# Start-up of the hybrid block reordered: the first projection group interleaved with the x transposes, its weight units staged in slots 8 to 11, and the biases loaded on a second DMA queue

A Trainium2 kernel in raw Bass, reviewed for correctness before it was run.

## The reference

~~~python
import jax, jax.numpy as jnp
from jax import lax
import numpy as np
D_MODEL = 1024
BATCH = 1
SEQ = 1024
DEPTH = 1
ML_WIDTH = D_MODEL // 2
ML_HEADS = 4
ML_HEAD_DIM = ML_WIDTH // ML_HEADS
ML_CHUNK = 128
G_WIDTH = D_MODEL // 4
G_HEADS = 4
G_HEAD_DIM = G_WIDTH // G_HEADS
G_CHUNK = 128
C_WIDTH = D_MODEL // 4
C_GROUPS = 4
CONV_WIDTH = 31
MIX_WIDTH = ML_WIDTH + G_WIDTH + C_WIDTH
P_IN = 4 * ML_WIDTH + 2 * ML_HEADS + 2 * G_WIDTH + 2 * C_WIDTH
N_EXPERTS = 16
N_GROUPS = 4
EXPERTS_PER_GROUP = N_EXPERTS // N_GROUPS
TOP_K = 2
D_EXPERT = D_MODEL // 2
DEEPNORM_ALPHA = (2.0 * DEPTH) ** 0.25
DEEPNORM_BETA = (8.0 * DEPTH) ** -0.25
LN_EPS = 1e-5
kernel_name = "hybrid_mlstm_gmlp_conv_groupmoe_deepnorm"
def layer_norm(x, w, b, eps=LN_EPS):
    xf = x.astype(jnp.float32)
    mu = xf.mean(-1, keepdims=True)
    var = jnp.square(xf - mu).mean(-1, keepdims=True)
    return ((xf - mu) * lax.rsqrt(var + eps) * w.astype(jnp.float32) + b.astype(jnp.float32)).astype(x.dtype)
def mlstm_chunkwise(q, k, v, i_pre, f_pre):
    B_, S_, H_, Dh = q.shape
    L = ML_CHUNK
    NC = S_ // L
    f32 = jnp.float32
    def chunks(t):
        return t.astype(f32).reshape(B_, NC, L, H_, -1).transpose(0, 3, 1, 2, 4)
    q_c = chunks(q)
    k_c = chunks(k) * (Dh ** -0.5)
    v_c = chunks(v)
    logi = i_pre.astype(f32).reshape(B_, NC, L, H_).transpose(0, 3, 1, 2)
    logf = jax.nn.log_sigmoid(f_pre.astype(f32)).reshape(B_, NC, L, H_).transpose(0, 3, 1, 2)
    b = jnp.cumsum(logf, axis=-1)
    g = b[..., -1]
    a = g[..., None] - b + logi
    def step(carry, xs):
        C, n, m = carry
        k_j, v_j, a_j, g_j = xs
        m_new = jnp.maximum(g_j + m, a_j.max(-1))
        w = jnp.exp(a_j - m_new[..., None])
        decay = jnp.exp(g_j + m - m_new)
        C_new = decay[..., None, None] * C + jnp.einsum('bhl,bhld,bhle->bhde', w, k_j, v_j)
        n_new = decay[..., None] * n + jnp.einsum('bhl,bhld->bhd', w, k_j)
        return (C_new, n_new, m_new), (C, n, m)
    init = (jnp.zeros((B_, H_, Dh, Dh), f32), jnp.zeros((B_, H_, Dh), f32), jnp.zeros((B_, H_), f32))
    xs = (jnp.moveaxis(k_c, 2, 0), jnp.moveaxis(v_c, 2, 0), jnp.moveaxis(a, 2, 0), jnp.moveaxis(g, 2, 0))
    _, (C_prev, n_prev, m_prev) = lax.scan(step, init, xs)
    C_prev = jnp.moveaxis(C_prev, 0, 2)
    n_prev = jnp.moveaxis(n_prev, 0, 2)
    m_prev = jnp.moveaxis(m_prev, 0, 2)
    causal = jnp.tril(jnp.ones((L, L), bool))
    log_d = jnp.where(causal, b[..., :, None] - b[..., None, :] + logi[..., None, :], -jnp.inf)
    log_inter = b + m_prev[..., None]
    m_row = jnp.maximum(log_inter, log_d.max(-1))
    p = jnp.einsum('bhcld,bhcsd->bhcls', q_c, k_c) * jnp.exp(log_d - m_row[..., None])
    w_inter = jnp.exp(log_inter - m_row)
    num = jnp.einsum('bhcls,bhcsd->bhcld', p, v_c) + w_inter[..., None] * jnp.einsum('bhcld,bhcde->bhcle', q_c, C_prev)
    den = p.sum(-1) + w_inter * jnp.einsum('bhcld,bhcd->bhcl', q_c, n_prev)
    h = num / jnp.maximum(jnp.abs(den), jnp.exp(-m_row))[..., None]
    return h.transpose(0, 2, 3, 1, 4).reshape(B_, S_, H_ * Dh)
def mixer(x, w_in, b_in, mlstm_norm_w, gmlp_norm_w, gmlp_norm_b, gmlp_ws, gmlp_bs,
          conv_w, conv_b, conv_norm_w, conv_norm_b, w_out):
    B_, S_, _ = x.shape
    proj = x @ w_in + b_in
    sizes = (ML_WIDTH,) * 4 + (ML_HEADS,) * 2 + (G_WIDTH,) * 2 + (C_WIDTH,) * 2
    q, k, v, o, i_pre, f_pre, gu, gv, ca, cb = jnp.split(proj, np.cumsum(sizes)[:-1].tolist(), axis=-1)
    heads = lambda t: t.reshape(B_, S_, ML_HEADS, ML_HEAD_DIM)
    h = mlstm_chunkwise(heads(q), heads(k), heads(v), i_pre, f_pre)
    hh = h.reshape(B_, S_, ML_HEADS, ML_HEAD_DIM)
    mu = hh.mean(-1, keepdims=True)
    var = jnp.square(hh - mu).mean(-1, keepdims=True)
    hh = ((hh - mu) * lax.rsqrt(var + 1e-6)).reshape(B_, S_, ML_WIDTH) * mlstm_norm_w.astype(jnp.float32)
    h_a = (jax.nn.sigmoid(o.astype(jnp.float32)) * hh).astype(x.dtype)
    u = jax.nn.gelu(gu)
    z = layer_norm(jax.nn.gelu(gv), gmlp_norm_w, gmlp_norm_b)
    z = z.reshape(B_, S_ // G_CHUNK, G_CHUNK, G_HEADS, G_HEAD_DIM)
    ws = gmlp_ws * jnp.tril(jnp.ones((G_CHUNK, G_CHUNK), gmlp_ws.dtype))
    z = jnp.einsum('hts,bcshd->bcthd', ws, z) + gmlp_bs.T[:, :, None]
    h_b = u * z.reshape(B_, S_, G_WIDTH)
    c = ca * jax.nn.sigmoid(cb)
    c = lax.conv_general_dilated(c, conv_w[:, None, :], window_strides=(1,),
                                 padding=[(CONV_WIDTH - 1, 0)],
                                 dimension_numbers=('NWC', 'WIO', 'NWC'),
                                 feature_group_count=C_WIDTH) + conv_b
    h_c = jax.nn.silu(layer_norm(c, conv_norm_w, conv_norm_b))
    return jnp.concatenate([h_a, h_b, h_c], axis=-1) @ w_out
def moe(x, router_w, router_b, w_gate, w_up, w_down):
    B_, S_, D_ = x.shape
    xt = x.reshape(B_ * S_, D_)
    s = jax.nn.sigmoid(xt.astype(jnp.float32) @ router_w.astype(jnp.float32))
    sel = s + router_b.astype(jnp.float32)
    gscore = lax.top_k(sel.reshape(-1, N_GROUPS, EXPERTS_PER_GROUP), 2)[0].sum(-1)
    gidx = jnp.argmax(gscore, axis=-1)
    in_group = (jnp.arange(N_EXPERTS) // EXPERTS_PER_GROUP)[None, :] == gidx[:, None]
    _, eidx = lax.top_k(jnp.where(in_group, sel, -jnp.inf), TOP_K)
    gate = jnp.take_along_axis(s, eidx, axis=1)
    gate = gate / gate.sum(-1, keepdims=True)
    combine = (jax.nn.one_hot(eidx, N_EXPERTS, dtype=jnp.float32) * gate[..., None]).sum(1).astype(x.dtype)
    out = jnp.zeros_like(xt)
    for e in range(N_EXPERTS):
        hid = jax.nn.silu(xt @ w_gate[e]) * (xt @ w_up[e])
        out = out + combine[:, e:e + 1] * (hid @ w_down[e])
    return out.reshape(B_, S_, D_)
def setup_inputs(seed: int = 0) -> dict:
    key = jax.random.key(seed)
    ks = jax.random.split(key, 24)
    f32 = jnp.float32
    nrm = lambda k, shape, scale: jax.random.normal(k, shape, f32) * scale
    L = DEPTH
    x = nrm(ks[0], (BATCH, SEQ, D_MODEL), 1.0)
    v_lo = 2 * ML_WIDTH
    w_in = nrm(ks[1], (L, D_MODEL, P_IN), D_MODEL ** -0.5)
    w_in = w_in.at[:, :, v_lo:v_lo + ML_WIDTH].multiply(DEEPNORM_BETA)
    f_lo = 4 * ML_WIDTH + ML_HEADS
    b_in = nrm(ks[2], (L, P_IN), 0.02).at[:, f_lo:f_lo + ML_HEADS].add(jnp.linspace(3.0, 6.0, ML_HEADS))
    mlstm_norm_w = 1.0 + nrm(ks[3], (L, ML_WIDTH), 0.02)
    gmlp_norm_w = 1.0 + nrm(ks[4], (L, G_WIDTH), 0.02)
    gmlp_norm_b = nrm(ks[5], (L, G_WIDTH), 0.02)
    gmlp_ws = nrm(ks[6], (L, G_HEADS, G_CHUNK, G_CHUNK), G_CHUNK ** -0.5)
    gmlp_bs = 1.0 + nrm(ks[7], (L, G_HEADS, G_CHUNK), 0.02)
    conv_w = nrm(ks[8], (L, CONV_WIDTH, C_WIDTH), CONV_WIDTH ** -0.5)
    conv_b = nrm(ks[9], (L, C_WIDTH), 0.02)
    conv_norm_w = 1.0 + nrm(ks[10], (L, C_WIDTH), 0.02)
    conv_norm_b = nrm(ks[11], (L, C_WIDTH), 0.02)
    w_out = nrm(ks[12], (L, MIX_WIDTH, D_MODEL), MIX_WIDTH ** -0.5 * DEEPNORM_BETA)
    ln1_w = 1.0 + nrm(ks[13], (L, D_MODEL), 0.02)
    ln1_b = nrm(ks[14], (L, D_MODEL), 0.02)
    router_w = nrm(ks[15], (D_MODEL, N_EXPERTS), D_MODEL ** -0.5)
    router_b = nrm(ks[16], (N_EXPERTS,), 0.01)
    w_gate = nrm(ks[17], (L, N_EXPERTS, D_MODEL, D_EXPERT), D_MODEL ** -0.5)
    w_up = nrm(ks[18], (L, N_EXPERTS, D_MODEL, D_EXPERT), D_MODEL ** -0.5)
    w_down = nrm(ks[19], (L, N_EXPERTS, D_EXPERT, D_MODEL), D_EXPERT ** -0.5 * DEEPNORM_BETA)
    ln2_w = 1.0 + nrm(ks[20], (L, D_MODEL), 0.02)
    ln2_b = nrm(ks[21], (L, D_MODEL), 0.02)
    return {"x": x, "w_in": w_in, "b_in": b_in, "mlstm_norm_w": mlstm_norm_w,
            "gmlp_norm_w": gmlp_norm_w, "gmlp_norm_b": gmlp_norm_b, "gmlp_ws": gmlp_ws, "gmlp_bs": gmlp_bs,
            "conv_w": conv_w, "conv_b": conv_b, "conv_norm_w": conv_norm_w, "conv_norm_b": conv_norm_b,
            "w_out": w_out, "ln1_w": ln1_w, "ln1_b": ln1_b, "router_w": router_w, "router_b": router_b,
            "w_gate": w_gate, "w_up": w_up, "w_down": w_down, "ln2_w": ln2_w, "ln2_b": ln2_b}
def reference(x, w_in, b_in, mlstm_norm_w, gmlp_norm_w, gmlp_norm_b, gmlp_ws, gmlp_bs,
              conv_w, conv_b, conv_norm_w, conv_norm_b, w_out, ln1_w, ln1_b, router_w, router_b,
              w_gate, w_up, w_down, ln2_w, ln2_b):
    for l in range(DEPTH):
        y = mixer(x, w_in[l], b_in[l], mlstm_norm_w[l], gmlp_norm_w[l], gmlp_norm_b[l], gmlp_ws[l], gmlp_bs[l],
                  conv_w[l], conv_b[l], conv_norm_w[l], conv_norm_b[l], w_out[l])
        x = layer_norm(DEEPNORM_ALPHA * x + y, ln1_w[l], ln1_b[l])
        y = moe(x, router_w, router_b, w_gate[l], w_up[l], w_down[l])
        x = layer_norm(DEEPNORM_ALPHA * x + y, ln2_w[l], ln2_b[l])
    return x
_drawn_inputs = setup_inputs
def setup_inputs(seed=0):
    import zlib
    import numpy as np
    out = dict(_drawn_inputs(seed))
    spreads = {}
    factors = {'mlstm_norm_w': 4.084,
     'gmlp_norm_w': 8.0,
     'gmlp_norm_b': 5.277,
     'gmlp_bs': 8.0,
     'conv_b': 2.928,
     'conv_norm_w': 4.363,
     'conv_norm_b': 4.345,
     'ln2_w': 2.952,
     'ln2_b': 2.749}
    for name, (base, spread) in spreads.items():
        noise = np.random.default_rng([zlib.crc32(name.encode()), seed]).standard_normal(out[name].shape)
        drawn = base * np.exp(spread * noise) if base else spread * noise
        out[name] = __import__('jax').numpy.asarray(drawn.astype(out[name].dtype))
    for name, factor in factors.items():
        out[name] = (out[name] * factor).astype(out[name].dtype)
    return out
~~~

## The kernel before

This version passed the check below.

Parts that the change does not touch are left out, as marked.

~~~python
from contextlib import ExitStack
import concourse.bass as bass
import numpy as np
from concourse import mybir
F32 = mybir.dt.float32
F32R = mybir.dt.float32r
I32 = mybir.dt.int32
BF16 = mybir.dt.bfloat16
ALU = mybir.AluOpType
AF = mybir.ActivationFunctionType
AX = mybir.AxisListType
P = 128
D = 1024
SEQ = 1024
KC = D // P
T = SEQ // P
HEADS = 4
DH = 128
MLW = HEADS * DH
GW = 256
GHD = GW // HEADS
CW = 256
TAPS = 31
NE = 16
NG = 4
EG = NE // NG
DE = 512
FC = DE // P
ALPHA = 2.0 ** 0.25
LN_EPS = 1e-5
ML_EPS = 1e-6
KSCALE = DH ** -0.5
GELU_IN = HEADS * 2
NEG = -1.0e30
TILES_MAX = (2 * SEQ + NE * (P - 1)) // P
SMALL = 1136
UNITS = 12
C_Q, C_K, C_V, C_O, C_GATE = 0, MLW, 2 * MLW, 3 * MLW, 4 * MLW
C_GU = C_GATE + 2 * HEADS
C_GV = C_GU + GW
C_CA = C_GV + GW
C_CB = C_CA + CW
GROUPS = [(C_GATE, 2 * HEADS + GW), (C_GV, GW), (C_CA, 2 * CW), (C_Q, MLW), (C_K, MLW), (C_V, MLW), (C_O, MLW)]
SETS = 5
JOBS = 8
DH2 = DE // 2
PASSES = ((0, 0), (1, 0), (0, 1))
PRIMED = 1
# ... lines 49 to 87 left out
def hybrid_kernel(nc, x, w_in, b_in, mlstm_norm_w, gmlp_norm_w, gmlp_norm_b, gmlp_ws, gmlp_bs,
# ... lines 89 to 91 left out
    with ctx:
        def sb(name, shape, dt=F32):
            return ctx.enter_context(nc.sbuf_tensor(name, shape, dt))
        def sem(name):
            return ctx.enter_context(nc.semaphore(name))
        def dram(name, shape, dt=F32):
            return nc.dram_tensor(name, shape, dt, kind="Internal").ap()
# ... lines 99 to 113 left out
        WR = sb("split_weights", [P, 24576], F32R)
        XR = sb("split_rows", [P, 2, KC, P], F32R)
        HR = sb("split_hidden", [P, 2, FC, P], F32R)
# ... lines 117 to 128 left out
        NF = 9130
# ... lines 130 to 158 left out
        NC_ = T * HEADS
# ... lines 160 to 192 left out
        place = sm(NE // 2)
        b_tm = at("a", 5, 512)
        mlw = at("a", MLW)
        gnw = at("a", 2, GW)
        wsT = at("a", HEADS, P)
        ev = at("a", 4, 512)
        ug = at("a", T, GW)
        gates = at("a", T, 2 * HEADS)
        wsl = ev[:, 2, :].rearrange("p (h n) -> p h n", h=HEADS)
        packed = ev[0:80, 3, 0:P]
        gt = at("a", 10, NC_)
        gT = at("a", 3, P)
# ... lines 205 to 208 left out
        def halves(v):
            return v.rearrange("p (h n) -> p h n", h=HEADS)
        kT = at("b", HEADS, P)
        vw = at("b", HEADS, DH + 1)
# ... lines 213 to 218 left out
        C = at("b", HEADS, DH + 1)
# ... lines 220 to 251 left out
        hid = at("d", DE)
        ys = at("d", D)
        ln2 = at("d", 2, D)
        last_rows = at("d", D)
        psum = ctx.enter_context(nc.psum_tensor("banks", [P, 8, 512], F32))
        def bank(i):
            return psum[:, i, :]
        def by_rows(v):
            return v.partition_broadcast(P)
        small_loads = [(b_tm[:, i, 0:w], by_rows(b_in[0, c:c + w])) for i, (c, w) in
                       enumerate(((C_GATE, 2 * HEADS + GW), (C_GV, GW), (C_K, MLW), (C_V, MLW), (C_O, MLW)))]
        small_loads += [(wsl, gmlp_ws[0].rearrange("h t s -> t h s")),
                        (mlw, by_rows(mlstm_norm_w[0])), (gnw[:, 0, :], by_rows(gmlp_norm_w[0])), (gnw[:, 1, :], by_rows(gmlp_norm_b[0])),
                        (packed[0:TAPS, :], conv_w[0, :, 0:P]), (packed[TAPS:2 * TAPS, :], conv_w[0, :, P:CW]),
                        (packed[68:72, :], gmlp_bs[0]),
                        (packed[72:76, :], b_in[0, C_Q:C_Q + MLW].rearrange("(f p) -> f p", p=P)),
                        (packed[76:80, :], b_in[0, C_CA:C_CA + 2 * CW].rearrange("(f p) -> f p", p=P)),
                        (rb, by_rows(router_b))]
        small_loads += [(packed[62 + 2 * i:64 + 2 * i, :], v[0].rearrange("(f p) -> f p", p=P)) for i, v in enumerate((conv_b, conv_norm_w, conv_norm_b))]
        SMALL_LOADS = len(small_loads)
        st_full = [sem(f"stage{i}_loaded") for i in range(UNITS)]
        small_in = sem("small_loaded")
        made = sem("constants_made")
        xt_ready, xt_hi, xt_lo = sem("x_transposed"), sem("x_hi"), sem("x_lo")
        w_hi, w_lo, w_free = sem("weights_hi"), sem("weights_lo"), sem("weights_used")
        proj_done, proj_read = sem("projected"), sem("projection_read")
        act_done = sem("projection_activated")
        og_ready = sem("output_gate_ready")
        ev_out = [sem(f"spill{i}_stored") for i in range(4)]
        dve_own, act_own = sem("dve_own"), sem("act_own")
        ws_ready, ws_read = sem("ws_transposed"), sem("ws_copied")
        gv_stats, gv_rstd, z_ready, z_mixed, hb_ready, hb_out = (
            sem(n) for n in ("gv_stats", "gv_rstd", "z_ready", "z_mixed", "hb_ready", "hb_stored"))
# ... lines 285 to 315 left out
        x1_back, y_in, stored = ([sem(f"{n}{i}") for i in range(SETS)] for n in ("x1_reloaded", "expert_rows_gathered", "stored"))
        x1_scaled, fin_stats, fin_rstd, scaled_ready, out_ready = (
            sem(n) for n in ("x1_scaled", "ln2_stats", "ln2_rstd", "ln2_scaled", "result_ready"))
        block = ctx.enter_context(nc.Block())
        waits_passed = sem("waits_passed")
        def wait_apart(eng, signal, count):
            eng.wait_ge(signal, count)
            eng.sem_inc(waits_passed, 1)
        def staged_unit(n):
            return stage[:, n % 8, :]
        up_bank, hidT_bank = (1, 7), (6, 0)
        WORD = T ** (NE // 2) - 1
        BEFORE = [6] * 4 + [5] * 4 + [0] * 4
        def unit_source(e, u):
            if u < 8:
                return (gate_v, up_v)[u // 4][bass.ds(e, 1), :, 2 * (u % 4):2 * (u % 4) + 2, :].rearrange("e p k n -> p (e k) n")
            a, f = divmod(u - 8, 2)
            return down_v[bass.ds(e, 1), :, a, f, :].rearrange("e p n -> p (e n)")
        def unit_slot(u):
            return stage[:, u, :].rearrange("p (k n) -> p k n", k=2) if u < 8 else stage[:, u, :]
        def unit_split(u, part):
            if u < 8:
                return (wg, wu)[u // 4][:, part, 2 * (u % 4):2 * (u % 4) + 2, :]
            return wd[:, part, u - 8, :]
        def wait_unit_used(eng, u, e, g):
            if u % 4 == 3:
                eng.wait_ge((gate_ps, up_ps, y_ps)[u // 4], (2 * g + 2) if u // 4 == 1 else (g + 1))
            else:
                eng.wait_ge(xw_used, e * 9 + (u // 4) * 3 + u % 4 + 1)
        def each_tile(eng, regs, body, own=None):
# ... lines 346 to 358 left out
            def expert(e, more):
# ... lines 360 to 362 left out
                with eng.If(extra > 0):
                    with eng.Fori(0, extra):
                        one(e, False, more)
                one(e, True, more)
            with eng.Fori(0, NE - 1) as i:
                expert(eng.snap(i, min_val=0, max_val=NE - 2), True)
            expert(NE - 1, False)
            if own:
                own.settle()
            return eng.snap(g_reg, min_val=NE, max_val=TILES_MAX)
        def load_unit(sp, e, u):
            sp.dma_start(unit_slot(u), unit_source(e, u)).then_inc(st_full[u], 16)
        def sp_experts(sp):
            sp.wait_ge(hT_ps, T)
# ... lines 377 to 408 left out
            for i in range(SETS):
                sp.wait_ge(stored[i], 16 * len(range(i, T, SETS)))
        def final(t, i):
            n = 3 * (t % SETS) + i
            return arena[:, n * D:(n + 1) * D] if n < 14 else last_rows
        def pool_experts(pool, own):
            def gather(j, first=False):
                if not first:
                    pool.wait_ge(xe_in, 16 * j)
# ... lines 418 to 432 left out
            for i, src in enumerate((ln2_w[0], ln2_b[0])):
                pool.dma_start(ln2[:, i, :], src.partition_broadcast(P)).then_inc(ln2_in, 16)
            pool.wait_ge(xw_lo, UNITS * NE)
            wait_apart(pool, y_out, PRIMED + total * 16)
# ... lines 437 to 512 left out
        def act_experts(act, own):
            act.wait_ge(lg_read, PRIMED + T)
            act.activation(rt[:, 0], logits, AF.Exp, scale=-1.0).then_inc(rt_exp, 1)
            def split_hi(e, u, before):
                act.wait_ge(st_full[u], (e + (BEFORE[u] + 1)) * 16)
                if before:
                    wait_unit_used(act, u, *before)
# ... lines 520 to 565 left out
        def dve_experts(dve, own):
# ... lines 567 to 574 left out
            dve.wait_ge(rt_exp, 1)
            dve.wait_ge(small_in, 16 * SMALL_LOADS)
            own.link(dve.tensor_scalar(rtv(0), rtv(0), 1.0, None, ALU.add))
            own.link(dve.reciprocal(rtv(0), rtv(0)))
# ... lines 579 to 583 left out
            own.link(dve.tensor_reduce(gsc.rearrange("p t g -> p (t g)"), pairs, AX.X, ALU.max))
            def first_max(dst, src, desc, n):
                own.link(dve.tensor_reduce(mx, src, AX.X, ALU.max))
                own.link(dve.tensor_tensor(dst, src, over(mx, n), ALU.is_equal))
# ... lines 588 to 675 left out
            def gated(t, i):
                xr = final(t, 2)
                return dve.scalar_tensor_tensor(xr, final(t, i), gatew[:, i, t:t + 1], xr, ALU.mult, ALU.add)
            for t in range(T + 1):
                if t < T:
                    dve.wait_ge(x1_scaled, t + 1)
                    dve.wait_ge(y_in[t % SETS], 32 * (t // SETS + 1))
                    first = own.done(gated(t, 0))
                if t > 0:
                    r = rs_f[:, t - 1:t]
# ... lines 686 to 688 left out
                if t < T:
                    dve.wait_ge(dve_own, first)
                    own.link(gated(t, 1))
                    for i in range(2):
                        last = dve.bn_stats(st_c[:, i, :], final(t, 2)[:, i * 512:(i + 1) * 512])
                    wait_apart(dve, dve_own, own.done(last))
                    dve.bn_aggr(mv_f[:, t, :], st_c).then_inc(fin_stats, 1)
                if t == 1:
                    dve.wait_ge(ln2_in, 32)
                if t > 0:
                    dve.wait_ge(fin_norm, t)
                    dve.tensor_tensor(final(t - 1, 0), final(t - 1, 1), ln2[:, 0, :], ALU.mult).then_inc(scaled_ready, 1)
        @block.sync
        def _(sp):
            for t in range(T):
                sp.dma_start(stage[:, t, :], x_tiles[t]).then_inc(st_full[t], 16)
            n = 0
            for c0, width in GROUPS:
                for u in range(4):
                    if n < 8:
                        sp.wait_ge(xt_ready, n + 1)
                    else:
                        sp.wait_ge(w_lo, n - 8 + 1)
                    sp.dma_start(staged_unit(n)[:, 0:2 * width].rearrange("p (k n) -> p k n", k=2),
                                 win_v[:, 2 * u:2 * u + 2, c0:c0 + width]).then_inc(st_full[n % 8], 16)
                    n += 1
            for k in range(KC):
                sp.wait_ge(w_lo, n - 8 + 1)
                sp.dma_start(staged_unit(n), wout_v[k]).then_inc(st_full[n % 8], 16)
                n += 1
            def load_kqv(ch):
                c, b = ch.c, ch.b
                rng = bass.ds(c * P, P)
                sp.dma_start(kin[b], k_dram[rng, :].rearrange("p (h n) -> p h n", h=HEADS)).then_inc(kq_in[b], 16)
                sp.dma_start(qin[b], q_dram[:, :, rng]).then_inc(kq_in[b], 16)
                sp.dma_start(vau[b][:, :, 0:DH], v_dram[rng, :].rearrange("p (h n) -> p h n", h=HEADS)).then_inc(v_in[b], 16)
# ... lines 725 to 735 left out
            def step(ch):
# ... lines 737 to 746 left out
                if ch.n < T:
                    load_x(ch)
            first = Chunk(0, 0, 0)
            sp.wait_ge(hb_out, 16)
            for i in range(4):
                sp.wait_ge(ev_out[i], 16 * 6)
            load_kqv(first)
            sp.wait_ge(nm_out, 16)
            load_nm(first)
            for i in range(4):
                sp.wait_ge(ev_out[i], 16 * 8)
            load_og_hb(first)
            for i, v in enumerate((ln1_w, ln1_b)):
                sp.dma_start(ln1[:, i, :], v[0].partition_broadcast(P)).then_inc(ln1_in, 16)
# ... lines 761 to 764 left out
        def _(pool):
# ... lines 766 to 768 left out
            pool.memset(ones[:, :], 1.0)
            own.link(pool.memset(ident[:, :], 0.0))
            pool.affine_select(out=ident[:, :], in_=ident[:, :], compare_op=ALU.not_equal, fill=1.0, base=0,
                               pattern=[[-1, P]], channel_multiplier=1).then_inc(made, 1)
            pool.affine_select(out=tri[:, :], in_=ones[:, :], compare_op=ALU.is_ge, fill=0.0, base=0,
                               pattern=[[1, P]], channel_multiplier=-1).then_inc(made, 1)
            for i in range(NE // 2):
                pool.memset(place[:, i:i + 1], float(T ** i))
            pool.iota(i_lo, pattern=[[1, P]], base=0, channel_multiplier=0, allow_small_or_imprecise_dtypes=True)
            pool.iota(i_desc, pattern=[[-1, NE]], base=NE, channel_multiplier=0, allow_small_or_imprecise_dtypes=True)
            pool.iota(i_thr, pattern=[[P, T - 1]], base=P, channel_multiplier=0, allow_small_or_imprecise_dtypes=True)
            own.link(pool.iota(i_tok, pattern=[[P, T]], base=0, channel_multiplier=1, allow_small_or_imprecise_dtypes=True))
            for dst, src in small_loads:
                pool.dma_start(dst, src).then_inc(small_in, 16)
            pool.wait_ge(small_in, 16 * SMALL_LOADS)
            pool.affine_select(out=wsl, in_=wsl, compare_op=ALU.is_ge, fill=0.0, base=0,
                               pattern=[[0, HEADS], [-1, P]], channel_multiplier=1).then_inc(made, 1)
            def weigh(ch):
                b = ch.b
# ... lines 788 to 796 left out
            for g in range(3, 7):
                for j in range(JOBS):
                    if g < 6:
                        pool.wait_ge(proj_read, g * JOBS + j + 1)
                    else:
                        pool.wait_ge(og_ready, j + 1)
                    if g == 3:
                        dst = q_dram[:, j // 2, (j % 2) * 512:(j % 2) * 512 + 512]
                    else:
                        dst = (k_dram, v_dram, og_dram)[g - 4][j * P:(j + 1) * P, :]
                    pool.dma_start(dst, ev[:, s % 4, :]).then_inc(ev_out[s % 4], 16)
                    s += 1
                    if g == 6 and j == 2:
# ... lines 810 to 824 left out
                    weigh(ch.plus(1))
            pool.wait_ge(w_lo, 28 + 4)
            pool.memset(vau[1][:, :, DH:DH + 1], 1.0).then_inc(ones_col, 1)
            pool.wait_ge(ones_col, 2)
            chunk_steps(pool, step)
            pool_experts(pool, own)
        @block.tensor
        def _(pe):
            pe.wait_ge(made, 2)
            for t in range(T):
                pe.wait_ge(st_full[t], 16)
                if t >= 2:
                    pe.wait_ge(xt_lo, t - 1)
                b = 4 + 2 * (t % 2)
                for k in range(KC):
                    last = pe.transpose(psum[:, b + k // 4, (k % 4) * P:(k % 4 + 1) * P], stage[:, t, k:D:KC], ident[:, :])
                last.then_inc(xt_ready, 1)
            pe.wait_ge(made, 3)
            pe.wait_ge(xt_lo, T)
            for h in range(HEADS):
                pe.transpose(bank(4)[:, h * P:(h + 1) * P], wsl[:, h, :], ident[:, :])
            pe.wait_ge(small_in, 16 * SMALL_LOADS)
            pe.transpose(bank(5)[:, 0:80], packed, ident[0:80, 0:80]).then_inc(ws_ready, 1)
            def group(g, width, features, turn=0, first=False, jobs=range(JOBS)):
                for j in jobs:
                    if not (first and j < 4):
                        pe.wait_ge(proj_read, g * JOBS + j - 3)
                    b = bank(j % 4)
                    for k in range(KC):
                        if j == 0 and k % 2 == 0:
                            pe.wait_ge(w_lo, g * 4 + k // 2 + 1)
                        for i, (hx, hw) in enumerate(((0, 0), (1, 0), (0, 1))):
                            if features:
                                f, half = (j // 2 + turn) % 4, j % 2
                                last = pe.matmul(b, wc[:, hw, k, f * P:(f + 1) * P], xT[:, hx, k, half * 512:half * 512 + 512],
                                                 start=(k == 0 and i == 0), stop=(k == KC - 1 and i == 2))
                            else:
                                last = pe.matmul(b[:, 0:width], xT[:, hx, k, j * P:(j + 1) * P], wc[:, hw, k, 0:width],
                                                 start=(k == 0 and i == 0), stop=(k == KC - 1 and i == 2))
                        if j == JOBS - 1 and k % 2 == 1 and k < KC - 1:
                            last.then_inc(w_free, 1)
                    last.then_inc(proj_done, 1)
            group(0, GROUPS[0][1], False, first=True)
            group(1, GROUPS[1][1], False)
            pe.wait_ge(g_logf, 1)
            pe.matmul(bank(5)[:, 0:NC_], tri[:, :], gt[:, 2, :], start=True, stop=True)
            pe.matmul(bank(5)[:, NC_:2 * NC_], ones[:, :], gt[:, 2, :], start=True, stop=True).then_inc(g_sums, 1)
            group(2, GROUPS[2][1], True, turn=2)
            pe.wait_ge(g_u, 1)
            pe.transpose(bank(5)[0:NC_, 128:256], uS, ident[:, :])
            pe.transpose(bank(5)[0:NC_, 256:384], gt[:, 6, :], ident[:, :]).then_inc(g_uT, 1)
            group(3, GROUPS[3][1], True)
            pe.wait_ge(g_cm, 1)
            pe.transpose(bank(5)[:, 384:384 + NC_], gT[0:NC_, 0, :], ident[0:NC_, 0:NC_])
            pe.transpose(bank(5)[0:1, 448:448 + NC_], gT[0:NC_, 1, 0:1], ident[0:NC_, 0:NC_]).then_inc(g_back, 1)
            pe.wait_ge(z_ready, 1)
            pe.wait_ge(ws_read, 1)
            for h in range(HEADS - 1):
                pe.matmul(bank((4, 6, 7)[h]), wsT[:, h, :], gvs[:, :, h * GHD:(h + 1) * GHD], start=True, stop=True).then_inc(z_mixed, 1)
            group(4, GROUPS[4][1], False)
            pe.wait_ge(hb_ready, 1)
            pe.matmul(bank(4), wsT[:, HEADS - 1, :], gvs[:, :, (HEADS - 1) * GHD:HEADS * GHD], start=True, stop=True).then_inc(z_mixed, 1)
            pe.wait_ge(g_m, 1)
            pe.matmul(bank(5)[:, 64:64 + 2 * NC_], ones[0:1, :], grow[0:1, 1:3, :], start=True, stop=True).then_inc(g_bc, 1)
            group(5, GROUPS[5][1], False)
            group(6, GROUPS[6][1], False, jobs=range(0, 1))
            pe.wait_ge(g_w, 1)
            pe.transpose(bank(5)[0:NC_, 0:P], gt[:, 0, :], ident[:, :]).then_inc(g_nmT, 1)
            def channel_sums(src, signal):
                for half in range(2):
                    for f in range(2):
                        last = pe.matmul(bank(6 + half), ones[:, :], src[:, f, half * 512:half * 512 + 512], start=(f == 0), stop=(f == 1))
                last.then_inc(signal, 1)
            group(6, GROUPS[6][1], False, jobs=range(1, 2))
            pe.wait_ge(taps_done, 1)
            pe.wait_ge(hb_ready, 4)
            channel_sums(acc, cv_sum)
            group(6, GROUPS[6][1], False, jobs=range(2, 5))
            pe.wait_ge(cv_sq, 1)
            channel_sums(gvs.rearrange("p t n -> p (t n)").rearrange("p (f n) -> p f n", f=2), cv_var)
            group(6, GROUPS[6][1], False, jobs=range(5, JOBS))
            def transpose_k(ch):
                pe.wait_ge(kq_in[ch.b], 32 * ch.r + 32)
                if ch.n >= 2:
                    pe.wait_ge(xr_lo, ch.c - 1)
                for h in range(HEADS):
                    last = pe.transpose(bank(0)[:, h * P:(h + 1) * P], kin[ch.b][:, h, :], ident[:, :])
                last.then_inc(kT_ps, 1)
            def scores(ch):
                pe.wait_ge(kq_in[ch.b], 32 * ch.r + 32)
                pe.wait_ge(kT_sb, ch.c + 1)
                for h in range(HEADS):
                    last = pe.matmul(bank(1)[:, h * P:(h + 1) * P], kT[:, h, :], qin[ch.b][:, h, :], start=True, stop=True)
                last.then_inc(st_ps, 1)
            def numerators(ch):
                c, b = ch.c, ch.b
                pe.wait_ge(v_in[b], 16 * ch.r + 16)
                pe.wait_ge(ones_col, 1 if ch.n == 0 else 2)
                pe.wait_ge(pt_sb, c + 1)
                pe.wait_ge(c_sb, c + 1)
                if ch.n >= 3:
                    pe.wait_ge(lg_read, PRIMED + c - 2)
                elif ch.n >= 1:
                    pe.wait_ge(num_sb, c)
                    pe.wait_ge(lg_read, PRIMED + c - 2)
                for h in range(HEADS):
                    o = (h % 2) * (DH + 1)
                    pe.matmul(psum[:, 4 + h // 2, o:o + DH + 1], qin[b][:, h, :], C[:, h, :], start=True, stop=True)
                for h in range(HEADS):
                    o = (h % 2) * (DH + 1)
                    last = pe.matmul(psum[:, 2 + h // 2, o:o + DH + 1], nm[b][:, h, :], vau[b][:, h, :], start=True, stop=True)
                last.then_inc(ii_ps, 1)
            def state_products(ch):
# ... lines 938 to 954 left out
            def transpose_x1(ch):
                pe.wait_ge(ln1_in, 48)
                pe.wait_ge(x1_ready, ch.c + 1)
                if ch.n < T - 2:
                    pe.wait_ge(num_sb, ch.c + 3)
                else:
                    pe.wait_ge(num_sb, T)
                    pe.wait_ge(lg_read, PRIMED + ch.c)
                for k in range(KC):
                    last = pe.transpose(psum[:, 2 + k // 4, (k % 4) * P:(k % 4 + 1) * P], x1s[:, k:D:KC], ident[:, :])
                last.then_inc(x1T_ps, 1)
            def route(ch):
# ... lines 967 to 970 left out
            def transpose_h(ch):
# ... lines 972 to 976 left out
                for h in range(HEADS):
                    pe.transpose(bank(0)[:, h * P:(h + 1) * P], ha[:, h, :], ident[:, :])
                for k in range(2):
                    last = pe.transpose(bank(1)[:, k * P:(k + 1) * P], hbin[ch.b][:, k * P:(k + 1) * P], ident[:, :])
                last.then_inc(hT_ps, 1)
            def step(ch):
# ... lines 983 to 1004 left out
                if routes:
                    route(ch.plus(-2))
            pe.wait_ge(proj_read, 7 * JOBS)
            transpose_k(Chunk(0, 0, 0))
            scores(Chunk(0, 0, 0))
            chunk_steps(pe, step)
            pe_experts(pe)
        @block.scalar
        def _(act):
            own = Links(act, act_own, "act_links")
            for t in range(T):
                act.wait_ge(xt_ready, t + 1)
                b = 4 + 2 * (t % 2)
                act.activation(xT[:, 0, :, t * P:(t + 1) * P], psum[:, b:b + 2, :].rearrange("p a (k n) -> p (a k) n", n=P),
                               AF.Copy).then_inc(xt_hi, 1)
            def split_hi(g, u):
                n, width = 4 * g + u, GROUPS[g][1]
                act.wait_ge(st_full[n % 8], 16 * (n // 8 + 2))
                if g and u < 3:
                    act.wait_ge(w_free, 3 * (g - 1) + u + 1)
                elif g:
                    act.wait_ge(proj_done, JOBS * g)
                act.activation(wc[:, 0, 2 * u:2 * u + 2, 0:width],
                               staged_unit(n)[:, 0:2 * width].rearrange("p (k n) -> p k n", k=2), AF.Copy).then_inc(w_hi, 1)
            for u in range(4):
                split_hi(0, u)
            for g in range(2):
                for t in range(T):
                    if t == T - 1:
                        for u in range(4):
                            split_hi(g + 1, u)
                    act.wait_ge(proj_read, g * JOBS + t + 1)
                    act.activation((ug, gvs)[g][:, t, :], ev[:, t % 2, 0:GW], AF.Gelu_apprx_tanh).then_inc(act_done, 1)
                if g == 0:
                    own.link(act.activation(gt[:, 0, :].rearrange("p (t h) -> p t h", t=T), gates[:, :, HEADS:2 * HEADS], AF.Abs))
                    own.link(act.activation(gt[:, 0, :], gt[:, 0, :], AF.Exp, scale=-1.0))
                    act.activation(gt[:, 1, :], gt[:, 0, :], AF.Ln, bias=1.0).then_inc(g_ln, 1)
            for j in range(4):
                act.wait_ge(proj_read, 2 * JOBS + j + 1)
                v = acc[:, j // 2, (j % 2) * 512:(j % 2) * 512 + 512]
                act.activation(v, v, AF.Sigmoid).then_inc(act_done, 1)
# ... lines 1046 to 1055 left out
            def output_gate(j):
                act.wait_ge(proj_read, 6 * JOBS + j + 1)
                act.activation(ev[:, j % 4, :], ev[:, j % 4, :], AF.Sigmoid).then_inc(act_done, 1)
            output_gate(0)
# ... lines 1060 to 1065 left out
                    act.wait_ge(cv_mid, 1)
                    act.activation(cv, acc, AF.Square).then_inc(cv_sq, 1)
            output_gate(4)
            act.wait_ge(cv_var, 1)
            own.link(act.activation(cv[:, 0, :], psum[:, 6:8, :].rearrange("p a n -> p (a n)"), AF.Ln, scale=1.0 / CW, bias=LN_EPS))
            act.activation(cv[:, 0, :], cv[:, 0, :], AF.Exp, scale=-0.5).then_inc(cv_rstd, 1)
            def split_wout(ks):
                for k in ks:
                    n = 28 + k
                    act.wait_ge(st_full[n % 8], 16 * (n // 8 + 2))
                    act.wait_ge(proj_done, JOBS * 7)
                    act.activation(wo[:, 0, k, :], staged_unit(n), AF.Copy).then_inc(w_hi, 1)
            def copy_kT(ch):
                act.wait_ge(kT_ps, ch.c + 1)
                act.activation(kT, bank(0).rearrange("p (h n) -> p h n", h=HEADS), AF.Copy).then_inc(kT_sb, 1)
            def decays(ch):
                act.wait_ge(nm_masked, ch.c + 1)
                for h in range(HEADS):
                    v = nm[ch.b][:, h, :]
                    last = act.activation(v, v, AF.Exp, bias=uS[:, bass.ds(ch.c * HEADS + h, 1)])
                last.then_inc(e_sb, 1)
            def scale_inter(ch):
# ... lines 1088 to 1094 left out
                last.then_inc(inter_sb, 1)
            def deviation(dst, var, eps, stats, count, signal):
                act.wait_ge(stats, count)
                act.activation(dst, var, AF.Sqrt, bias=eps).then_inc(signal, 1)
            def copy_x1T(ch):
                act.wait_ge(x1T_ps, PRIMED + ch.c + 1)
# ... lines 1101 to 1128 left out
            decays(Chunk(0, 0, 0))
            for j in range(5, JOBS):
                output_gate(j)
            copy_kT(Chunk(0, 0, 0))
            split_wout(range(4))
            act.wait_ge(cv_norm, 1)
            for f in range(2):
                last = act.activation(acc[:, f, :], acc[:, f, :], AF.Silu, scale=convc[:, 1, f:f + 1], bias=convc[:, 2, f:f + 1])
            last.then_inc(cv_done, 1)
            chunk_steps(act, step, own)
            act_experts(act, own)
        @block.vector
        def _(dve):
            own = Links(dve, dve_own, "dve_links")
            dve.memset(cpad[:, :, 0:TAPS - 1], 0.0)
            own.link(dve.memset(gT[:, 2, :], 0.0))
            for t in range(T):
                dve.wait_ge(xt_hi, t + 1)
                b = 4 + 2 * (t % 2)
                dve.tensor_tensor(xT[:, 1, :, t * P:(t + 1) * P], psum[:, b:b + 2, :].rearrange("p a (k n) -> p (a k) n", n=P),
                                  xT[:, 0, :, t * P:(t + 1) * P].bitcast(F32), ALU.subtract).then_inc(xt_lo, 1)
            def split_lo(g, u):
                n, width = 4 * g + u, GROUPS[g][1]
                dve.wait_ge(w_hi, n + 1)
                dve.tensor_tensor(wc[:, 1, 2 * u:2 * u + 2, 0:width],
                                  staged_unit(n)[:, 0:2 * width].rearrange("p (k n) -> p k n", k=2),
                                  wc[:, 0, 2 * u:2 * u + 2, 0:width].bitcast(F32), ALU.subtract).then_inc(w_lo, 1)
            for u in range(4):
                split_lo(0, u)
            dve.wait_ge(ws_ready, 1)
            own.link(dve.tensor_copy(cols, bank(5)[:, 0:80]))
            dve.tensor_copy(wsT, bank(4).rearrange("p (h n) -> p h n", h=HEADS)).then_inc(ws_read, 1)
            dve.wait_ge(small_in, 16 * SMALL_LOADS)
            f_pre, i_pre = gates[:, :, HEADS:2 * HEADS], gates[:, :, 0:HEADS]
            def tab(r):
                return gt[:, r, :].rearrange("p (t h) -> p t h", t=T)
            for g in range(2):
                for t in range(T):
                    if t == T - 1:
                        for u in range(4):
                            split_lo(g + 1, u)
                    n = g * JOBS + t
                    dve.wait_ge(proj_done, n + 1)
                    o = 0
                    if g == 0:
                        o = 2 * HEADS
                        dve.tensor_tensor(gates[:, t, :], bank(t % 4)[:, 0:o], b_tm[:, 0, 0:o], ALU.add)
                    if n >= 2:
                        dve.wait_ge(act_done, n - 1)
                    dve.tensor_tensor(ev[:, t % 2, 0:GW], bank(t % 4)[:, o:o + GW], b_tm[:, g, o:o + GW], ALU.add).then_inc(proj_read, 1)
                    if g == 1 and t == 3:
                        dve.wait_ge(g_ln, 1)
                        dve.scalar_tensor_tensor(tab(2), f_pre, 0.0, tab(1), ALU.min, ALU.subtract).then_inc(g_logf, 1)
            def gv_statistics():
                for t in range(T):
                    dve.wait_ge(act_done, T + t + 1)
                    own.link(dve.bn_stats(st_a[:, t, :], gvs[:, t, :]))
                    last = dve.bn_aggr(mv_a[:, t, :], st_a[:, t, :])
                last.then_inc(gv_stats, 1)
            def gate_sums():
                dve.wait_ge(g_sums, 1)
                dve.tensor_copy(gt[:, 3, :], bank(5)[:, 0:NC_])
                own.link(dve.tensor_copy(gt[:, 4, :], bank(5)[:, NC_:2 * NC_]))
                own.link(dve.tensor_tensor(uS.rearrange("p (t h) -> p t h", t=T), i_pre, tab(3), ALU.subtract))
                dve.tensor_tensor(gt[:, 6, :], gt[:, 4, :], uS, ALU.add).then_inc(g_u, 1)
            for j in range(JOBS):
                if j == JOBS - 1:
                    for u in range(4):
                        split_lo(3, u)
                n = 2 * JOBS + j
                f, half = (j // 2 + 2) % 4, j % 2
                dve.wait_ge(proj_done, n + 1)
                if f >= 2:
                    dve.tensor_scalar(acc[:, f - 2, half * 512:half * 512 + 512], bank(j % 4), bq_fm[:, 4 + f:5 + f], None,
                                      ALU.add).then_inc(proj_read, 1)
                else:
                    dve.wait_ge(act_done, 2 * T + 4)
                    dve.scalar_tensor_tensor(cpad[:, f, TAPS - 1 + half * 512:TAPS - 1 + half * 512 + 512], bank(j % 4),
                                             bq_fm[:, 4 + f:5 + f], acc[:, f, half * 512:half * 512 + 512],
                                             ALU.add, ALU.mult).then_inc(proj_read, 1)
# ... lines 1209 to 1212 left out
            def tap(i):
                for f in range(2):
                    if i == 0:
                        last = dve.tensor_scalar(acc[:, f, :], cpad[:, f, 0:SEQ], convw[:, f, 0:1], convc[:, 0, f:f + 1], ALU.mult, ALU.add)
                    else:
                        last = dve.scalar_tensor_tensor(acc[:, f, :], cpad[:, f, i:i + SEQ], convw[:, f, i:i + 1], acc[:, f, :],
                                                        ALU.mult, ALU.add)
                return own.done(last)
            dve.wait_ge(proj_read, 3 * JOBS)
            tapped = tap(0)
            def z_norm():
# ... lines 1224 to 1264 left out
            for g in range(3, 7):
                for j in range(JOBS):
# ... lines 1267 to 1275 left out
                    else:
                        dve.tensor_tensor(ev[:, s % 4, :], bank(j % 4), b_tm[:, g - 2, :], ALU.add).then_inc(proj_read, 1)
                    s += 1
                    for _ in range(2 if j % 2 else 1):
# ... lines 1280 to 1429 left out
_INS = ["x", "w_in", "b_in", "mlstm_norm_w", "gmlp_norm_w", "gmlp_norm_b", "gmlp_ws", "gmlp_bs", "conv_w", "conv_b",
        "conv_norm_w", "conv_norm_b", "w_out", "ln1_w", "ln1_b", "router_w", "router_b", "w_gate", "w_up", "w_down",
        "ln2_w", "ln2_b"]
def kernel(**inputs):
# ... lines 1434 to 1437 left out
    for name in _INS:
        a = np.ascontiguousarray(inputs[name])
        arrays[f"in_{name}"] = a
        args.append(nc.dram_tensor(f"in_{name}", a.shape, mybir.dt.from_np(a.dtype), kind="ExternalInput").ap())
    args.append(nc.dram_tensor("out_dram", (1, SEQ, D), F32, kind="ExternalOutput").ap())
# ... lines 1443 to 1446 left out
~~~

## The change

The change shortens the start of the kernel. The four weight units of the first projection group go to staging slots 8 to 11, so they load without waiting for x tiles to leave slots 0 to 7, and each x tile is transposed, split and multiplied as a pipeline instead of in separate phases. The projection biases get their own semaphore and are issued from the scalar engine's queue, so vector work on the first group does not wait for the other small loads. The transposes of the spatial weights and packed constants move behind the first group.

~~~diff
--- before.py
+++ after.py
@@ -257,11 +257,11 @@
         def bank(i):
             return psum[:, i, :]
         def by_rows(v):
             return v.partition_broadcast(P)
-        small_loads = [(b_tm[:, i, 0:w], by_rows(b_in[0, c:c + w])) for i, (c, w) in
+        bias_loads = [(b_tm[:, i, 0:w], by_rows(b_in[0, c:c + w])) for i, (c, w) in
                        enumerate(((C_GATE, 2 * HEADS + GW), (C_GV, GW), (C_K, MLW), (C_V, MLW), (C_O, MLW)))]
-        small_loads += [(wsl, gmlp_ws[0].rearrange("h t s -> t h s")),
+        small_loads = [(wsl, gmlp_ws[0].rearrange("h t s -> t h s")),
                         (mlw, by_rows(mlstm_norm_w[0])), (gnw[:, 0, :], by_rows(gmlp_norm_w[0])), (gnw[:, 1, :], by_rows(gmlp_norm_b[0])),
                         (packed[0:TAPS, :], conv_w[0, :, 0:P]), (packed[TAPS:2 * TAPS, :], conv_w[0, :, P:CW]),
                         (packed[68:72, :], gmlp_bs[0]),
                         (packed[72:76, :], b_in[0, C_Q:C_Q + MLW].rearrange("(f p) -> f p", p=P)),
@@ -269,9 +269,9 @@
                         (rb, by_rows(router_b))]
         small_loads += [(packed[62 + 2 * i:64 + 2 * i, :], v[0].rearrange("(f p) -> f p", p=P)) for i, v in enumerate((conv_b, conv_norm_w, conv_norm_b))]
         SMALL_LOADS = len(small_loads)
         st_full = [sem(f"stage{i}_loaded") for i in range(UNITS)]
-        small_in = sem("small_loaded")
+        small_in, bias_in = sem("small_loaded"), sem("biases_loaded")
         made = sem("constants_made")
         xt_ready, xt_hi, xt_lo = sem("x_transposed"), sem("x_hi"), sem("x_lo")
         w_hi, w_lo, w_free = sem("weights_hi"), sem("weights_lo"), sem("weights_used")
         proj_done, proj_read = sem("projected"), sem("projection_read")
@@ -321,12 +321,16 @@
         def wait_apart(eng, signal, count):
             eng.wait_ge(signal, count)
             eng.sem_inc(waits_passed, 1)
         def staged_unit(n):
-            return stage[:, n % 8, :]
+            return stage[:, staged_slot(n), :]
+        def staged_slot(n):
+            return 8 + n if n < 4 else n % 8
+        def staged_count(n):
+            return 16 * (1 if n < 4 else n // 8 + (1 if n % 8 < 4 else 2))
         up_bank, hidT_bank = (1, 7), (6, 0)
         WORD = T ** (NE // 2) - 1
-        BEFORE = [6] * 4 + [5] * 4 + [0] * 4
+        BEFORE = [staged_count(28 + (u - 4) % 8) // 16 for u in range(8)] + [1] * 4
         def unit_source(e, u):
             if u < 8:
                 return (gate_v, up_v)[u // 4][bass.ds(e, 1), :, 2 * (u % 4):2 * (u % 4) + 2, :].rearrange("e p k n -> p (e k) n")
             a, f = divmod(u - 8, 2)
@@ -699,20 +703,24 @@
                     dve.wait_ge(fin_norm, t)
                     dve.tensor_tensor(final(t - 1, 0), final(t - 1, 1), ln2[:, 0, :], ALU.mult).then_inc(scaled_ready, 1)
         @block.sync
         def _(sp):
-            for t in range(T):
+            def load_x_tile(t):
                 sp.dma_start(stage[:, t, :], x_tiles[t]).then_inc(st_full[t], 16)
+            load_x_tile(0)
             n = 0
             for c0, width in GROUPS:
                 for u in range(4):
-                    if n < 8:
-                        sp.wait_ge(xt_ready, n + 1)
-                    else:
+                    if 4 <= n < 12:
+                        sp.wait_ge(xt_ready, n % 8 + 1)
+                    elif n >= 12:
                         sp.wait_ge(w_lo, n - 8 + 1)
                     sp.dma_start(staged_unit(n)[:, 0:2 * width].rearrange("p (k n) -> p k n", k=2),
-                                 win_v[:, 2 * u:2 * u + 2, c0:c0 + width]).then_inc(st_full[n % 8], 16)
+                                 win_v[:, 2 * u:2 * u + 2, c0:c0 + width]).then_inc(st_full[staged_slot(n)], 16)
                     n += 1
+                if n == 4:
+                    for t in range(1, T):
+                        load_x_tile(t)
             for k in range(KC):
                 sp.wait_ge(w_lo, n - 8 + 1)
                 sp.dma_start(staged_unit(n), wout_v[k]).then_inc(st_full[n % 8], 16)
                 n += 1
@@ -830,22 +838,16 @@
             pool_experts(pool, own)
         @block.tensor
         def _(pe):
             pe.wait_ge(made, 2)
-            for t in range(T):
+            def transpose_x(t):
                 pe.wait_ge(st_full[t], 16)
                 if t >= 2:
                     pe.wait_ge(xt_lo, t - 1)
                 b = 4 + 2 * (t % 2)
                 for k in range(KC):
                     last = pe.transpose(psum[:, b + k // 4, (k % 4) * P:(k % 4 + 1) * P], stage[:, t, k:D:KC], ident[:, :])
                 last.then_inc(xt_ready, 1)
-            pe.wait_ge(made, 3)
-            pe.wait_ge(xt_lo, T)
-            for h in range(HEADS):
-                pe.transpose(bank(4)[:, h * P:(h + 1) * P], wsl[:, h, :], ident[:, :])
-            pe.wait_ge(small_in, 16 * SMALL_LOADS)
-            pe.transpose(bank(5)[:, 0:80], packed, ident[0:80, 0:80]).then_inc(ws_ready, 1)
             def group(g, width, features, turn=0, first=False, jobs=range(JOBS)):
                 for j in jobs:
                     if not (first and j < 4):
                         pe.wait_ge(proj_read, g * JOBS + j - 3)
@@ -863,9 +865,19 @@
                                                  start=(k == 0 and i == 0), stop=(k == KC - 1 and i == 2))
                         if j == JOBS - 1 and k % 2 == 1 and k < KC - 1:
                             last.then_inc(w_free, 1)
                     last.then_inc(proj_done, 1)
-            group(0, GROUPS[0][1], False, first=True)
+            transpose_x(0)
+            for j in range(JOBS):
+                if j + 1 < T:
+                    transpose_x(j + 1)
+                pe.wait_ge(xt_lo, j + 1)
+                group(0, GROUPS[0][1], False, first=True, jobs=[j])
+            pe.wait_ge(made, 3)
+            for h in range(HEADS):
+                pe.transpose(bank(4)[:, h * P:(h + 1) * P], wsl[:, h, :], ident[:, :])
+            pe.wait_ge(small_in, 16 * SMALL_LOADS)
+            pe.transpose(bank(5)[:, 0:80], packed, ident[0:80, 0:80]).then_inc(ws_ready, 1)
             group(1, GROUPS[1][1], False)
             pe.wait_ge(g_logf, 1)
             pe.matmul(bank(5)[:, 0:NC_], tri[:, :], gt[:, 2, :], start=True, stop=True)
             pe.matmul(bank(5)[:, NC_:2 * NC_], ones[:, :], gt[:, 2, :], start=True, stop=True).then_inc(g_sums, 1)
@@ -1011,29 +1023,35 @@
             pe_experts(pe)
         @block.scalar
         def _(act):
             own = Links(act, act_own, "act_links")
-            for t in range(T):
+            for dst, src in bias_loads:
+                act.dma_start(dst, src).then_inc(bias_in, 16)
+            def x_hi(t):
                 act.wait_ge(xt_ready, t + 1)
                 b = 4 + 2 * (t % 2)
                 act.activation(xT[:, 0, :, t * P:(t + 1) * P], psum[:, b:b + 2, :].rearrange("p a (k n) -> p (a k) n", n=P),
                                AF.Copy).then_inc(xt_hi, 1)
             def split_hi(g, u):
                 n, width = 4 * g + u, GROUPS[g][1]
-                act.wait_ge(st_full[n % 8], 16 * (n // 8 + 2))
+                act.wait_ge(st_full[staged_slot(n)], staged_count(n))
                 if g and u < 3:
                     act.wait_ge(w_free, 3 * (g - 1) + u + 1)
                 elif g:
                     act.wait_ge(proj_done, JOBS * g)
                 act.activation(wc[:, 0, 2 * u:2 * u + 2, 0:width],
                                staged_unit(n)[:, 0:2 * width].rearrange("p (k n) -> p k n", k=2), AF.Copy).then_inc(w_hi, 1)
+            x_hi(0)
             for u in range(4):
                 split_hi(0, u)
+            x_hi(1)
             for g in range(2):
                 for t in range(T):
                     if t == T - 1:
                         for u in range(4):
                             split_hi(g + 1, u)
+                    if g == 0 and t + 2 < T:
+                        x_hi(t + 2)
                     act.wait_ge(proj_read, g * JOBS + t + 1)
                     act.activation((ug, gvs)[g][:, t, :], ev[:, t % 2, 0:GW], AF.Gelu_apprx_tanh).then_inc(act_done, 1)
                 if g == 0:
                     own.link(act.activation(gt[:, 0, :].rearrange("p (t h) -> p t h", t=T), gates[:, :, HEADS:2 * HEADS], AF.Abs))
@@ -1071,9 +1089,9 @@
             act.activation(cv[:, 0, :], cv[:, 0, :], AF.Exp, scale=-0.5).then_inc(cv_rstd, 1)
             def split_wout(ks):
                 for k in ks:
                     n = 28 + k
-                    act.wait_ge(st_full[n % 8], 16 * (n // 8 + 2))
+                    act.wait_ge(st_full[staged_slot(n)], staged_count(n))
                     act.wait_ge(proj_done, JOBS * 7)
                     act.activation(wo[:, 0, k, :], staged_unit(n), AF.Copy).then_inc(w_hi, 1)
             def copy_kT(ch):
                 act.wait_ge(kT_ps, ch.c + 1)
@@ -1139,11 +1157,10 @@
             act_experts(act, own)
         @block.vector
         def _(dve):
             own = Links(dve, dve_own, "dve_links")
-            dve.memset(cpad[:, :, 0:TAPS - 1], 0.0)
             own.link(dve.memset(gT[:, 2, :], 0.0))
-            for t in range(T):
+            def x_lo(t):
                 dve.wait_ge(xt_hi, t + 1)
                 b = 4 + 2 * (t % 2)
                 dve.tensor_tensor(xT[:, 1, :, t * P:(t + 1) * P], psum[:, b:b + 2, :].rearrange("p a (k n) -> p (a k) n", n=P),
                                   xT[:, 0, :, t * P:(t + 1) * P].bitcast(F32), ALU.subtract).then_inc(xt_lo, 1)
@@ -1152,14 +1169,14 @@
                 dve.wait_ge(w_hi, n + 1)
                 dve.tensor_tensor(wc[:, 1, 2 * u:2 * u + 2, 0:width],
                                   staged_unit(n)[:, 0:2 * width].rearrange("p (k n) -> p k n", k=2),
                                   wc[:, 0, 2 * u:2 * u + 2, 0:width].bitcast(F32), ALU.subtract).then_inc(w_lo, 1)
+            x_lo(0)
             for u in range(4):
                 split_lo(0, u)
-            dve.wait_ge(ws_ready, 1)
-            own.link(dve.tensor_copy(cols, bank(5)[:, 0:80]))
-            dve.tensor_copy(wsT, bank(4).rearrange("p (h n) -> p h n", h=HEADS)).then_inc(ws_read, 1)
-            dve.wait_ge(small_in, 16 * SMALL_LOADS)
+            own.link(dve.memset(cpad[:, :, 0:TAPS - 1], 0.0))
+            x_lo(1)
+            dve.wait_ge(bias_in, 16 * len(bias_loads))
             f_pre, i_pre = gates[:, :, HEADS:2 * HEADS], gates[:, :, 0:HEADS]
             def tab(r):
                 return gt[:, r, :].rearrange("p (t h) -> p t h", t=T)
             for g in range(2):
@@ -1175,11 +1192,18 @@
                         dve.tensor_tensor(gates[:, t, :], bank(t % 4)[:, 0:o], b_tm[:, 0, 0:o], ALU.add)
                     if n >= 2:
                         dve.wait_ge(act_done, n - 1)
                     dve.tensor_tensor(ev[:, t % 2, 0:GW], bank(t % 4)[:, o:o + GW], b_tm[:, g, o:o + GW], ALU.add).then_inc(proj_read, 1)
+                    if g == 0 and t + 2 < T:
+                        x_lo(t + 2)
                     if g == 1 and t == 3:
                         dve.wait_ge(g_ln, 1)
                         dve.scalar_tensor_tensor(tab(2), f_pre, 0.0, tab(1), ALU.min, ALU.subtract).then_inc(g_logf, 1)
+                if g == 0:
+                    dve.wait_ge(small_in, 16 * SMALL_LOADS)
+                    dve.wait_ge(ws_ready, 1)
+                    own.link(dve.tensor_copy(cols, bank(5)[:, 0:80]))
+                    dve.tensor_copy(wsT, bank(4).rearrange("p (h n) -> p h n", h=HEADS)).then_inc(ws_read, 1)
             def gv_statistics():
                 for t in range(T):
                     dve.wait_ge(act_done, T + t + 1)
                     own.link(dve.bn_stats(st_a[:, t, :], gvs[:, t, :]))
~~~

## The check

The check is the build for the chip, then a run in the instruction-level simulator with its race detector on. The run must end, and the outputs must be finite and agree with the reference within bounds. The ways it can end:

A. it passes
B. a data race: two accesses to the same memory (SBUF, PSUM or DRAM) that nothing orders, a PSUM bank conflict among them
C. a semaphore race: a wait that different increments can meet, or an increment or clear that is not ordered with a wait and can change what the wait sees
D. deadlock or hang: instructions wait on each other for ever, whether the build finds the cycle, the simulator stops, or the run times out
E. NaN or inf turns up in an output or on the way
F. wrong values: finite, but they differ from the reference by more than the check allows
G. a read of memory that was never written or still holds another tile's data, or an access out of bounds
H. the build refuses the kernel: no space, an operand or instruction that the hardware rules do not allow, or a check of the builder such as low-precision accumulation
I. the chip stops the program with an error

## The review, before the run

**Staging slots and counts.** `staged_slot` sends n=0..3 to slots 8..11 and the rest to `n % 8`.
- Slots 4..7 receive x, 4, 12, 20, 28. `staged_count` gives 32, 48, 64, 80 for those units.
- Slots 0..3 receive x, 8, 16, 24, 32. The counts are again 32, 48, 64, 80.
- Slots 8..11 receive one load, and the count is 16.
- `BEFORE` therefore becomes 5 for u<8 and 1 for u≥8, which matches `(e + (BEFORE[u] + 1)) * 16` in the experts.
- The w_out units keep their old slots, so later reuse of the staging area behind `w_lo` 28+4 is unaffected.

**Refills.** Units 4..7 wait `xt_ready` 5..8. Units 8..11 wait 1..4, which are already met by then. From n=12, `w_lo` n-7 means unit n-8 has been split, and that unit held the same slot. Every refill follows the last read of the slot. No `st_full` increment can arrive before an earlier wait on it has passed.

**Deadlock, traced.**
- PE trip j transposes x(j+1) under `xt_lo` ≥ j, then needs `xt_lo` ≥ j+1.
- That comes from `x_lo(j)`, which for j≥2 runs in vector trip j-2 after `proj_done` j-1. PE has already given that.
- `x_hi(j)` is in scalar trip j-2. It needs `xt_ready` j+1 from PE trip j-1, and `proj_read` j-2 from the previous scalar trip.
- From j=4, PE needs `proj_read` ≥ j-3, which is older.
- At t=7, `split_hi(1,u)` needs `w_free` 1..3 and `proj_done` 8. PE job 7 needs only `xt_lo` 8 (vector t=5) and `proj_read` 4. There is no cycle.
- After group 0 the vector engine waits for `ws_ready`. PE reaches it without needing anything further from the vector engine.

**PSUM.** x tiles use bank pairs 4/5 and 6/7, and projections use banks 0..3. A pair is rewritten only after `xt_lo` t-1, which follows both readers. The `wsl` and `packed` transposes into banks 4 and 5 follow `xt_lo` 8. The later gate sums in bank 5 wait `g_logf`, which the vector engine signals after the linked copy of `cols`. Bank 4 is next written behind `ws_read`.

**Weights and xT.** With `jobs=[j]`, the `w_lo` waits still occur at j=0 and `w_free` still fires at j=7. Job j reads only columns of x tile j. `xt_lo` j+1 covers the hi half too, because `x_lo` waited `xt_hi`.

**Biases and small loads.** Five DMAs add 80 to `bias_in`, and the vector engine waits for exactly `16 * len(bias_loads)`. They are fp32 broadcasts without a cast, so the scalar queue can carry them. Of the parts shown, only the vector engine reads `b_tm`. The remaining 13 loads are waited for through the recomputed `SMALL_LOADS`. `cols` and `wsT` are first used after group 0. `wsl` and `packed` sit in `ev` slots 2 and 3, while groups 0 and 1 write only slots 0 and 1.

**Least trusted place: what else lives in slots 8..11.** The declarations of `stage`, `cpad`, `acc` and `gvs` are not shown, and the sizes suggest the arena overlays them. The `cpad` memset moved behind `split_lo(0, u)`, which fits `cpad` lying there.
- In that case it follows the vector reads in program order, and the scalar reads through `w_hi`.
- `gvs` is first written after `proj_read` 9 and `acc` in group 2, so both come later as well.
- A conflict needs something written at the very start, such as `b_tm`, `mlw`, `gnw` or `gT`, to lie in these slots. The visible code cannot exclude that, but the deliberate memset move suggests the overlay was respected.
- The experts' reuse follows `hT_ps` T, long after the splits.

**Numerics** are unchanged: the same three products in the same order.

A 77%, B 11%, C 2%, D 3%, E 1%, F 2%, G 2%, H 2%, I 0%.
Forecast: A

## The result

The version failed with a data race.

~~~text
RaceCondition: Single-core race (core 0)
WRITE(arena) without proper synchronization with prior op READ(arena) which is DVE instruction #3, but this WRITE is only synchronized with DVE instructions through #1.
Prior Instruction I-4859 : DVE TensorTensor wait:S[weights_hi]>=1 out=[dt.float32r@split_weights_set+20480:[[24576, 128], [512, 2], [1, 264]]] in=[dt.float32@arena_set+8192:[[14400, 128], [1, 528]], dt.float32@split_weights_set+16384:[[24576, 128], [512, 2], [1, 264]]] op=AluOpType.subtract  update:S[weights_lo]++1
Current Instruction I-4866 : DVE Memset out=[dt.float32@arena_set+8192:[[14400, 128], [1056, 2], [1, 30]]] mode=Const constant=0  update:S[dve_own]++1
~~~

## The repair

A later version passed the same check. Against the failing version:

~~~diff
--- before.py
+++ after.py
@@ -1167,18 +1167,19 @@
             def split_lo(g, u):
                 n, width = 4 * g + u, GROUPS[g][1]
                 dve.wait_ge(w_hi, n + 1)
                 dve.tensor_tensor(wc[:, 1, 2 * u:2 * u + 2, 0:width],
                                   staged_unit(n)[:, 0:2 * width].rearrange("p (k n) -> p k n", k=2),
                                   wc[:, 0, 2 * u:2 * u + 2, 0:width].bitcast(F32), ALU.subtract).then_inc(w_lo, 1)
             x_lo(0)
             for u in range(4):
                 split_lo(0, u)
+            dve.wait_ge(w_lo, 4)
             own.link(dve.memset(cpad[:, :, 0:TAPS - 1], 0.0))
             x_lo(1)
             dve.wait_ge(bias_in, 16 * len(bias_loads))
             f_pre, i_pre = gates[:, :, HEADS:2 * HEADS], gates[:, :, 0:HEADS]
             def tab(r):
                 return gt[:, r, :].rearrange("p (t h) -> p t h", t=T)
             for g in range(2):
                 for t in range(T):
                     if t == T - 1:
~~~

## Why

**The fault.** Two edits meet on the vector engine. The first sends weight units n=0..3 to new slots:

`return 8 + n if n < 4 else n % 8`

The second moves the clearing of the convolution padding from the start of the vector program to behind the four splits that read those slots:

`for u in range(4):`
`    split_lo(0, u)`
`own.link(dve.memset(cpad[:, :, 0:TAPS - 1], 0.0))`

**The bytes.** The message counts in elements. The two `split_weights` offsets differ by 20480 − 16384 = 4096, which is one hi/lo part of 8 × 512.

- Slot 8 starts at 8 × 1024 = 8192. The group is 264 wide, so each unit reads 2 × 264 = 528 elements. Unit 0 reads 8192..8719, and unit 1, in slot 9, reads 9216..9743.
- The memset has base 8192, a row step of 1056, two rows and 30 columns. It writes 8192..8221 and 9248..9277.

The memset therefore overwrites bytes that `split_lo(0, 0)` and `split_lo(0, 1)` read. In the earlier version these units used slots 0 to 3, and the memset was the vector engine's first instruction, so there was no such overlap with a split.

**The order.** The vector instructions count out as #1 the `gT` memset, #2 `x_lo(0)`, #3 `split_lo(0, 0)`. The message's `wait:S[weights_hi]>=1` fits n=0.

Between #3 and the padding memset, the vector engine waits only on `w_hi` 2, 3 and 4, the scalar engine's signals. `split_hi(0, u)` waits for `st_full` only, so those signals carry no news of a finished `split_lo`. The splits report completion on `w_lo`, which nothing on the vector engine waits for here.

The vector engine had proof of completion only for #1. This agrees with "only synchronized with DVE instructions through #1"; that the proof comes from `own.link` on the `gT` memset is inferred. The checker did not accept program order on the vector engine as ordering, so it reports a write after a read that nothing shows to be finished.

The scalar reads of the same slots are not the problem. They are ordered by `w_hi`, and the DMA writes come before them by `st_full`.

**The repair.** It is one line, `dve.wait_ge(w_lo, 4)`, before the memset. Only `split_lo` is shown raising `w_lo`, and exactly four splits have been issued by then, so 4 means all four have completed. The instructions waited for are already ahead of the wait in the same queue, and none needs anything behind it, so it cannot deadlock.

This cures the missing order rather than silencing the check, because a real completion now stands between the reads and the write. The repaired version passed with no other change, so the slot counts, `BEFORE`, the bias queue and the interleaving needed nothing.

If the splits finish in issue order, a count of 2 would cover the memset's own bytes, since only units 0 and 1 overlap it (not run). A count of 4 also covers slot 10, which holds the tail of `cpad`: 8192 + 2112 = 10304 lies past 10240.

**Not settled.** The run stopped at the first conflict. The overlap with unit 1 follows from the arithmetic and was not reported.

## On a chip

Nothing shown proves harm on a chip. The Trainium skill's page "VectorE: DVE Perf Modes" measures stale data between two adjacent Vector instructions only for a read after a write, and there one intervening Vector operation removed it; here the order is a write after a read, and `split_lo(0, 2)` and `split_lo(0, 3)` stand between the last overlapping read and the memset. Probably only the checker objects, but no measurement shown covers this case.

## The review in hindsight

The review found the right place. It named slots 8..11 as least trusted, and from the moved memset it inferred that `cpad` lies there, although the declarations are left out.

It then closed the suspicion with this step: "In that case it follows the vector reads in program order, and the scalar reads through `w_hi`." The second half holds. The first half took program order on one engine as ordering, without asking which semaphore told the vector engine that `split_lo` had finished.

The printed code gives a hint, though for reads after writes: there this kernel does not rely on it. `dve.wait_ge(dve_own, first)` stands between two dependent vector operations, and `wait_apart(dve, dve_own, own.done(last))` stands between `bn_stats` and `bn_aggr`. Listing the vector engine's waits before the memset gives, beside whatever `own.link` adds for the `gT` memset, `xt_hi` and `w_hi`, both raised by the scalar engine, and no `w_lo`. Given the overlay it had already supposed, that list points to B.

Its counts of staging loads, refills and deadlock paths stand: the repair left all of them alone.

## What to carry to other kernels

When a buffer is moved onto memory that another buffer shares, list every earlier access to those bytes, including accesses by the engine that now writes them. For each one, find a wait or an explicit drain that shows that access complete; program order on one engine did not satisfy the race detector here, even for a write after a read. A wait on a signal from an engine other than the one that made the access counts only if a chain of waits leads from the completion of that access to that signal.
